# A change to a kernel

A Trainium2 kernel in raw Bass. Each change is traced through the code before it is run; then its result is given, and at the end why.

## The inputs

From the reference program:

~~~python
D_MODEL = 1024
BATCH = 1
SEQ = 256
DEPTH = 1
N_MIXERS = 2
EPS = 1e-5
CONV_WIDTH = 31
CONF_INNER = D_MODEL
SSM_EXPAND = 2
D_INNER = SSM_EXPAND * D_MODEL
SSM_HEAD_DIM = 64
SSM_HEADS = D_INNER // SSM_HEAD_DIM
SSM_GROUPS = 8
SSM_STATE = 128
SSM_CONV = 4
SSD_CHUNK = 128
SSM_CONV_DIM = D_INNER + 2 * SSM_GROUPS * SSM_STATE
SSM_IN_WIDTH = 2 * D_INNER + 2 * SSM_GROUPS * SSM_STATE + SSM_HEADS
N_EXPERTS = 32
TOP_K = 4
D_FF = D_MODEL
SWIGLU_LIMIT = 7.0
SWIGLU_ALPHA = 1.702
MOE_BLOCK = 256
kernel_name = 'hybrid_conformer_mamba2_moe_adaln'
~~~

## The kernel

This version passes the check below. Parts that the changes do not touch are left out, as marked.

~~~python
from contextlib import ExitStack
import concourse.bass as bass
from concourse import mybir
F32 = mybir.dt.float32
BF16 = mybir.dt.bfloat16
I32 = mybir.dt.int32
U32 = mybir.dt.uint32
ALU = mybir.AluOpType
ACT = mybir.ActivationFunctionType
AX = mybir.AxisListType
P = 128
EPS = 1e-5
LIMIT = 7.0
ALPHA = 1.702
TOP_K = 4
# ... lines 16 to 21 stand in the diff
PE_STEPS = 6
BLK = 32
def build_trunk(nc, x, c, ada_w, ada_b, mix_g, ffn_g, pw1_w, pw1_b, dw_w, dw_b, ln_g, ln_b,
                pw2_w, pw2_b, router_w, router_b, exp_w1, exp_b1, exp_w2, exp_b2, final_g, out):
    T, D = x.shape[1], x.shape[2]
    E = router_w.shape[2]
    F = exp_w2.shape[2]
    TAPS = dw_w.shape[1]
    PAD = TAPS - 1
    KT = D // P
    TT = T // P
    H = F // 2
# ... lines 34 to 45 left out
    with ctx:
        def sb(name, shape, dt=F32):
            return ctx.enter_context(nc.sbuf_tensor(name, shape, dt))
# ... lines 49 to 52 left out
        hT = sb("hT", [P, KT, T])
        acc = sb("acc", [P, TT, D])
        STEPS = (TAPS + SHIFTS - 1) // SHIFTS
        NB = P // BLK
# ... lines 57 to 59 left out
        UB = 8
# ... lines 61 to 63 left out
        hsplit = arena[:, 0:3 * TT * D // 2].bitcast(BF16).rearrange("p (a t d) -> p a t d", a=3, t=TT)
# ... lines 65 to 73 left out
        onehotT = sb("onehotT", [P, 2, TT, P])
# ... lines 75 to 83 left out
        actT = sb("actT", [P, 8, P])
# ... lines 85 to 92 left out
        ysb = sb("ysb", [P, 2, H])
# ... lines 94 to 99 left out
        b1s = sb("b1s", [3 * E, 2 * F], BF16)
        b1f = sb("b1f", [E, 2 * F])[:, :]
        b2f = sb("b2f", [P, H])
        g2half = sb("g2half", [P, H])
        g2full = sb("g2full", [P, D])
        rw = sb("rw", [P, KT, E])
        rb = sb("rb", [E, 1])
        ident = sb("ident", [P, P])
        mean_of = sb("mean_of", [P, P])
        ones_bf = sb("ones_bf", [P, P], BF16)
        before = sb("before", [P, P], BF16)
        pick = sb("pick", [P, 2, P])
# ... lines 112 to 118 stand in the diff
        top = sb("top", [P, TT, 8])
        topi = sb("topi", [P, TT, 8], U32)
        topf = sb("topf", [P, TT, TOP_K])
        negm = sb("negm", [P, TT])
        prob = sb("prob", [P, TT, TOP_K])
        psum4 = sb("psum4", [P, TT])
        rp4 = sb("rp4", [P, TT])
        gatek = sb("gatek", [P, TT, TOP_K])
        hits, gates4 = (flat[:, at:at + TT * TOP_K * E].rearrange("p (t k e) -> p t k e", t=TT, k=TOP_K)
                        for at in (D, D + TT * TOP_K * E))
# ... lines 129 to 131 left out
        over = sb("over", [P, E])
        wide = sb("wide", [P, E + 2], I32)
        extras = sb("extras", [P, 1], I32)
        slot = sb("slot", [P, TT, E + 2])
# ... lines 136 to 138 left out
        ranked = sb("ranked", [P, E])
# ... lines 140 to 145 left out
        over2 = sb("over2", [P, E])
        onehot_bf = sb("onehot_bf", [P, 2, TT, WIDE], BF16)
        bias_of = sb("bias_of", [3 * E, 2, WIDE], BF16)
# ... lines 149 to 157 left out
        bank = [ctx.enter_context(nc.psum_tensor(f"bank{n}", [P, 512], F32)) for n in range(8)]
        S_PS = [bank[6:8], bank[4:6]]
# ... lines 160 to 162 left out
        used = sem("chunks_used")
        s_const, s_const_v = sem("const_ready"), sem("const_v_ready")
# ... lines 165 to 185 left out
        g_clamped, sig_ready, act_ready, aT_done, aT_ready = (sem(n) for n in
            ("g_clamped", "sigmoid_ready", "act_ready", "act_turned", "actT_ready"))
        y_ready, sc_done, acc_done, u_clamped, mid_act = (sem(n) for n in
            ("y_ready", "scattered", "accumulated", "u_clamped", "glu_product"))
        s_fin2, s_gain = sem("final_scaled_1"), sem("gain_applied")
        s_xcol, x_sel, s_seq = sem("extra_columns"), sem("extra_selected"), sem("sequence_ready")
        s_sum, s_ssq, s_fr, s_fin, s_ff = sem("sum_ready"), sem("sumsq_ready"), sem("final_root"), sem("final_scaled"), sem("final_rstd")
        block = ctx.enter_context(nc.Block())
        C0, MG, FG, PB1, DB, LG, LB, PB2, AB = 0, 8, 16, 24, 40, 48, 56, 64, 72
        def w_slot(n):
            return ring[:, n % RING, :]
# ... lines 197 to 211 stand in the diff
            return 2 if m == WIDE else P // m
        def span(m):
            return D // parts(m)
        def up_to(m, n, r):
            return bank[2 * r + n][:, :] if m == WIDE else bank[n][m * r:m * r + m, 0:span(m)]
        @block.sync
        def _(sp):
# ... lines 219 to 221 left out
            for n, (what, k) in enumerate(stream):
                if n >= RING:
                    sp.wait_ge(used, n - RING + 1)
                dst = w_slot(n)
                if what == "ada":
                    src = ada_w[0, (k % KT) * P:(k % KT + 1) * P, k // KT * 2048:(k // KT + 1) * 2048]
                elif what == "pw1":
                    dst = dst.rearrange("p (h k n) -> p h k n", h=2, k=KT)
                    src = pw1_v[:, :, :, k * P:(k + 1) * P]
                else:
                    dst = dst.rearrange("p (k n) -> p k n", k=KT)
                    src = pw2_v[:, :, k * 256:(k + 1) * 256]
                sp.dma_start(dst, src).then_inc(landed[n % RING], 16)
                if n == RING - 1:
# ... lines 236 to 238 left out
                    sp.dma_start(g2full[:, :], ada_b[0, 5 * D:6 * D].partition_broadcast(P)).then_inc(s_g2b, 16)
                    sp.wait_ge(s_b2z, 1)
                    for r in range(2):
                        sp.dma_start(b2f[64 * r:64 * r + E, :], exp_b2[0, :, r * H:(r + 1) * H]).then_inc(s_g2b, 16)
            w1_rows = exp_w1[0].rearrange("e (k p) n -> e k p n", p=P)
            w2_rows = exp_w2[0].rearrange("e (q p a) n -> e q p (a n)", p=P, a=2)
            def expert(i, e):
                for q in range(NCH):
                    sp.wait_ge(used, i * NCH + (CH_EXP + q - RING + 1))
                    if q < KT:
                        dst = w_slot(q)
                        src = w1_rows[bass.ds(e, 1), q, :, :].rearrange("e p n -> (e p) n")
                    else:
                        dst = w_slot(q)
                        src = w2_rows[bass.ds(e, 1), q - KT, :, :].rearrange("e p n -> (e p) n")
                    sp.dma_start(dst, src).then_inc(landed[q], 16)
# ... lines 255 to 269 left out
        def _(pool):
            n = [0]
            def step(ins):
                n[0] += 1
                ins.then_inc(pool_s, 1)
            pool.memset(dwrow, 0.0).then_inc(s_pad, 1)
            pool.memset(b2f[:, :], 0.0).then_inc(s_b2z, 1)
            step(pool.memset(ident[:, :], 0.0))
            step(pool.memset(pick[:, :, :], 0.0))
            step(pool.memset(before[:, :], 1.0))
            pool.wait_ge(pool_s, 3)
            pool.affine_select(out=ident[:, :], in_=ident[:, :], compare_op=ALU.not_equal, fill=1.0,
                               base=0, pattern=[[-1, P]], channel_multiplier=1).then_inc(s_const, 1)
            for r in range(2):
                pool.affine_select(out=pick[:, r, :], in_=pick[:, r, :], compare_op=ALU.not_equal, fill=1.0,
                                   base=-(64 + 32 * r), pattern=[[0, P]], channel_multiplier=1).then_inc(s_const, 1)
            pool.affine_select(out=before[:, :], in_=before[:, :], compare_op=ALU.is_gt, fill=0.0,
                               base=0, pattern=[[1, P]], channel_multiplier=-1).then_inc(s_const, 1)
            pool.iota(iota_w[:, :], pattern=[[1, WIDE]], base=0, channel_multiplier=0,
                      allow_small_or_imprecise_dtypes=True).then_inc(s_const, 1)
# ... lines 290 to 295 stand in the diff
            pool.memset(ubuf, 0.0).then_inc(s_pad, 1)
            pool.memset(ushift, 0.0).then_inc(s_pad, 1)
            for b in (0, 2):
                t, d0 = b // 2, (b % 2) * 512
                pool.wait_ge(s_mid, b + 1)
                pool.tensor_tensor(hsplit[:, 2, t, d0:d0 + 512], rest[b], hsplit[:, 1, t, d0:d0 + 512],
                                   ALU.subtract).then_inc(s_lo, 1)
        @block.scalar
        def _(a):
            n = [0]
            def step(ins):
                n[0] += 1
                ins.then_inc(act_s, 1)
                return n[0]
            def row(v, at, k):
                a.dma_start(vrow[at:at + k, :], v.rearrange("(r b) -> r b", b=P)).then_inc(s_vec, 16)
            row(c[0], C0, 8)
# ... lines 313 to 328 left out
            a.activation(vcol[:, :], bank[0][:, 0:120], ACT.Copy).then_inc(v_vec, 1)
            a.wait_ge(v_vec, 1)
            a.activation(cact[:, :], vcol[:, C0:C0 + KT], ACT.Silu).then_inc(s_cact, 1)
            for b in range(2):
                a.wait_ge(p_x, b + 1)
                a.activation(xT[:, 2 * b:2 * b + 2, :], bank[2 + b][:, :].rearrange("p (k s) -> p k s", k=2),
                             ACT.Copy).then_inc(v_xa, 1)
# ... lines 336 to 346 left out
            def modrow_out(g):
                a.wait_ge(used, number["ada", g * KT + KT - 1] + 1)
                if g:
                    a.wait_ge(p_row, g)
                a.activation(modrow, bank[7 - g % 2][:, :], ACT.Copy).then_inc(s_row, 1)
# ... lines 352 to 366 left out
            for t in range(KT):
                a.wait_ge(used, number["pw1", t] + 1)
# ... lines 369 to 387 left out
            for m in range(KT):
                a.wait_ge(p_pw2, m // 2 + 1) if m % 2 == 0 else a.wait_ge(used, number["pw2", m // 2] + 1)
# ... lines 390 to 393 left out
                a.activation(glu[:, m % 2, :], bank[1 + m % 4][:, 0:T], ACT.Identity,
                             scale=modcol[:, 1, m:m + 1], bias=g1b[:, m:m + 1]).then_inc(s_y2, 1)
# ... lines 396 to 405 left out
            for b in range(4):
                t, d0 = b // 2, (b % 2) * 512
                a.wait_ge(p_x2, b + 1)
                a.activation(acc[:, t, d0:d0 + 512], bank[1 + b][:, :], ACT.Copy).then_inc(s_x2c, 1)
            a.dma_start(fng, final_g.partition_broadcast(P)).then_inc(s_fng, 16)
            def high(b):
                t, d0 = b // 2, (b % 2) * 512
                a.wait_ge(p_h2, b + 1)
                a.activation(hsplit[:, 0, t, d0:d0 + 512], bank[1 + b][:, :], ACT.Copy).then_inc(s_hi, 1)
# ... lines 415 to 418 left out
            for b in range(4):
                t, d0 = b // 2, (b % 2) * 512
                a.wait_ge(s_rest, b + 1)
                a.activation(hsplit[:, 1, t, d0:d0 + 512], rest[b], ACT.Copy).then_inc(s_mid, 1)
            a.wait_ge(s_negm, 1)
            for t in range(TT):
                a.activation(prob[:, t, :], top[:, t, 0:TOP_K], ACT.Exp, bias=negm[:, t:t + 1],
# ... lines 426 to 432 stand in the diff
                else:
                    a.activation(xg[:, b, :, 0:m], bank[4][:, 0:KT * m].rearrange("p (k s) -> p k s", k=KT),
                                 ACT.Copy).then_inc(xg_ready, 1)
            def oT_out(cnt, b):
                a.wait_ge(oT_done, cnt)
# ... lines 438 to 452 stand in the diff
            def item(it, j, ws):
                i, i2 = it * UNROLL, it * (2 * UNROLL) + 2 * j
                either(a, ws[j + 1], SIZES[j], lambda m: sigmoids(i2, m))
                either(a, ws[j + 2], SIZES[1 - j], lambda m: xg_out(i + (j + 2), 1 - j, m))
                oT_out(i + (j + 2), 1 - j)
                either(a, ws[j + 1], SIZES[j], lambda m: actT_out(i2, m))
# ... lines 459 to 465 stand in the diff
                for j in range(UNROLL):
                    item(it, j, ws)
            more = a.value_load(extras[0:1, 0:1], min_val=0, max_val=EXTRA)
            with a.If(more > 0):
                with a.Fori(0, more) as i:
                    xw = a.value_load(xwide[0:1, bass.ds(i, 1)], min_val=0, max_val=1)
                    oT_out(i + (E + 2), 0)
                    either(a, xw, REST, lambda m: xg_out(i + (E + 2), 0, m))
                    either(a, xw, REST, lambda m: sigmoids(i * 2 + 2 * E, m))
                    either(a, xw, REST, lambda m: actT_out(i * 2 + 2 * E, m))
            a.activation(fin[:, 0:1], eps[:, :], ACT.Sqrt).then_inc(s_fr, 1)
            for t in range(TT):
                a.wait_ge(acc_done, more * 2 + (2 * E + 2 + t))
                a.activation(ring[:, t, 0:D], acc[:, t, :], ACT.Square, accum_out=ssq[:, t:t + 1]).then_inc(s_ssq, 1)
                a.wait_ge(s_ssq, t + 1)
                a.wait_ge(s_fr, t + 1)
                a.activation(fin[:, t:t + 1], ssq[:, t:t + 1], ACT.Sqrt, scale=1.0 / D,
# ... lines 483 to 485 left out
            a.activation(acc[:, 0, :], fgain, ACT.Copy, scale=frstd[:, 0:1]).then_inc(s_fin, 1)
        @block.vector
        def _(v):
            n = [0]
            def step(ins):
                n[0] += 1
                ins.then_inc(dve, 1)
                return n[0]
            def link(ins):
                v.wait_ge(dve, step(ins))
# ... lines 496 to 501 stand in the diff
            step(v.memset(wide[:, :], 0))
            step(v.memset(seq[:, 0:1], 0))
            step(v.memset(seq[:, 1:2], 1))
            step(v.memset(seq[:, E + 1:E + 2], E + 1))
# ... lines 506 to 512 stand in the diff
            v.wait_ge(dve, n[0])
            step(v.memset(tie[:, 0:1], -float(E * E * E)))
            v.tensor_reduce(eye[:, :], ident[:, :].rearrange("p (j c) -> p c j", j=SHIFTS), AX.X, ALU.add
                            ).then_inc(s_eye, 1)
            for b in range(2):
                v.wait_ge(p_x, b + 3)
# ... lines 519 to 532 left out
            def modulation(g):
                v.wait_ge(p_row, g + 1)
                turned = bank[0][:, :].rearrange("p (q j r) -> p j q r", q=4, j=4)[:, :, :, 0]
                v.tensor_tensor(modcol[:, g, :].rearrange("p (j q) -> p j q", j=4), turned,
                                vcol[:, AB + 16 * g:AB + 16 * g + 16].rearrange("p (j q) -> p j q", j=4),
                                ALU.add).then_inc(s_mod, 1)
# ... lines 539 to 543 left out
            for k in range(KT):
                v.tensor_scalar(hT[:, k, :], hT[:, k, :], a1[:, k:k + 1], modcol[:, 0, k:k + 1],
                                ALU.mult, ALU.add).then_inc(s_h, 1)
# ... lines 547 to 553 left out
            def tap_weights(t):
                if t >= 2:
                    v.wait_ge(p_taps, t - 1)
                at = NB * (t % 4)
                v.tensor_tensor(taps_w[:, t % 2, 0:PE_STEPS, :, :],
                                wcol[:, t // 4, 0:PE_STEPS, at:at + NB].unsqueeze(3).to_broadcast([P, PE_STEPS, NB, BLK]),
                                eye[:, :].unsqueeze(1).unsqueeze(1).to_broadcast([P, PE_STEPS, NB, BLK]),
                                ALU.mult).then_inc(s_tapw, 1)
            def gated(t):
# ... lines 563 to 565 left out
                v.scalar_tensor_tensor(out=ubuf[:, t % 2, UB:UB + T], in0=bank[1 + t % 2][:, 0:T],
                                       scalar=vcol[:, PB1 + t:PB1 + t + 1], in1=glu[:, t % 2, :],
                                       op0=ALU.add, op1=ALU.mult).then_inc(s_u, 1)
# ... lines 569 to 576 left out
            def late_taps(t):
                last = [0, 0]
                for m in range(LATE):
                    side = m % 2
                    w = dwcol[:, t, m:m + 1]
                    at = UB + PE_STEPS * SHIFTS + m - PAD
# ... lines 583 to 593 left out
            def all_taps(t):
                v.wait_ge(p_taps, t + 1)
                v.tensor_tensor(conv[:, t, :], conv[:, t, :], bank[3 + t % 2][:, 0:T], ALU.add).then_inc(s_conv, 1)
            def sums(t):
# ... lines 598 to 602 left out
                else:
                    v.wait_ge(s_stat, t)
                    v.tensor_tensor(stat[:, 0:T], stat[:, 0:T], conv[:, t, :], ALU.add)
                    v.tensor_tensor(stat[:, T:2 * T], stat[:, T:2 * T], csq[:, t % 2, :], ALU.add).then_inc(s_stat, 1)
# ... lines 607 to 620 left out
            def centre(q):
                v.tensor_tensor(conv[:, 2 * q:2 * q + 2, :], conv[:, 2 * q:2 * q + 2, :],
                                over_tiles(bank[5][:, 0:T], 2), ALU.subtract).then_inc(s_cent, 1)
            v.wait_ge(p_st, 2)
            v.wait_ge(s_m2, 1)
            v.tensor_tensor(lnvar, bank[5][:, T:2 * T], lnvar, ALU.subtract).then_inc(s_var, 1)
# ... lines 627 to 632 left out
            for q in range(4):
                v.tensor_tensor(conv[:, 2 * q:2 * q + 2, :], conv[:, 2 * q:2 * q + 2, :],
                                over_tiles(rstd, 2), ALU.mult).then_inc(s_nrm, 1)
# ... lines 636 to 650 left out
            v.tensor_copy(b1s[0:E, :], b1f).then_inc(s_b1f, 1)
            v.wait_ge(s_b1f, 1)
            v.tensor_tensor(r1, b1f, b1s[0:E, :], ALU.subtract).then_inc(s_b1f, 1)
            v.wait_ge(s_b1f, 2)
            v.tensor_copy(b1s[E:2 * E, :], r1).then_inc(s_b1f, 1)
# ... lines 656 to 658 left out
            v.tensor_tensor(b1s[2 * E:3 * E, :], r1, mid, ALU.subtract).then_inc(s_b1f, 1)
            for m in range(KT):
                v.wait_ge(s_y2, m + 1)
                v.tensor_tensor(xT[:, m, :], xT[:, m, :], glu[:, m % 2, :], ALU.add).then_inc(s_x2, 1)
            v.wait_ge(s_x2, KT)
            rstd_out(3)
            for q in range(5):
                if q < 4:
                    v.tensor_tensor(hT[:, 2 * q:2 * q + 2, :], xT[:, 2 * q:2 * q + 2, :],
                                    over_tiles(rstd, 2), ALU.mult).then_inc(s_n2, 1)
                if q:
                    k = 2 * q - 1
                    v.wait_ge(s_n2, q)
                    v.tensor_scalar(hT[:, k, :], hT[:, k, :], a2[:, k:k + 1], modcol[:, 1, 8 + k:9 + k],
                                    ALU.mult, ALU.add).then_inc(s_h2v, 1)
            v.wait_ge(s_n2, 4)
            v.tensor_tensor(ysb[:, 0, :], b2f[:, :], g2half[:, :], ALU.mult).then_inc(y_ready, 1)
# ... lines 676 to 678 left out
            v.tensor_scalar(logT[:, :], bank[6][0:E, 0:T], rb[:, 0:1], None, ALU.add).then_inc(s_logT, 1)
# ... lines 680 to 684 left out
            v.tensor_scalar(negm[:, :], top[:, :, 0], -1.0, None, ALU.mult).then_inc(s_negm, 1)
# ... lines 686 to 695 left out
            def rest_of(b):
                t, d0 = b // 2, (b % 2) * 512
                v.wait_ge(s_hi, b + 1)
                v.tensor_tensor(rest[b], bank[1 + b][:, :], hsplit[:, 0, t, d0:d0 + 512], ALU.subtract
                                ).then_inc(s_rest, 1)
            def low(b):
                t, d0 = b // 2, (b % 2) * 512
                v.wait_ge(s_mid, b + 1)
                v.tensor_tensor(hsplit[:, 2, t, d0:d0 + 512], rest[b], hsplit[:, 1, t, d0:d0 + 512],
                                ALU.subtract).then_inc(s_lov, 1)
            rest_of(0)
            rest_of(1)
            v.wait_ge(p_pos, 1)
            link(v.scalar_tensor_tensor(out=slot[:, :, 1:E + 1], in0=bank[0][:, 0:TT * E].rearrange("p (t e) -> p t e", t=TT),
                                        scalar=1.0, in1=mask[:, :, :], op0=ALU.add, op1=ALU.mult))
            link(v.tensor_scalar(slot[:, :, 1:E + 1], slot[:, :, 1:E + 1], -1.0, None, ALU.add))
            counts = bank[0][:, TT * E:TT * E + E]
# ... lines 713 to 724 stand in the diff
                    v.tensor_scalar(onehot[:, b, t, :], iota, slot[:, t, bass.ds(e, 1)], None,
                                    ALU.is_equal).then_inc(sel_ready, 1)
                    v.tensor_scalar(onehot_bf[:, b, t, 0:m], iota[:, 0:m], slot[:, t, bass.ds(e, 1)], None,
                                    ALU.is_equal).then_inc(sel_ready, 1)
# ... lines 729 to 735 stand in the diff
            link(v.reciprocal(rp4[:, :], psum4[:, :]))
            for t in range(TT):
                step(v.tensor_scalar(gatek[:, t, :], prob[:, t, :], rp4[:, t:t + 1], None, ALU.mult))
            v.wait_ge(dve, n[0])
            for t in range(TT):
                step(v.tensor_tensor(gates4[:, t, :, :], hits[:, t, :, :],
                                     gatek[:, t, :].unsqueeze(2).to_broadcast([P, TOP_K, E]), ALU.mult))
            v.wait_ge(dve, n[0])
            link(v.tensor_reduce(gate[:, :, 1:E + 1], gates4[:, :, :, :].rearrange("p t k e -> p t e k"), AX.X,
                                 ALU.add))
            for t in range(TT):
                v.tensor_copy(gate4[:, t, bass.ds(0, 2, 2), :], gate[:, t, 1:E + 1].unsqueeze(1).to_broadcast([P, 2, E])
                              ).then_inc(s_gate, 1)
            v.wait_ge(p_gT, 1)
            v.tensor_copy(onehotT[:, 1, :, :], bank[7][:, 0:T].rearrange("p (t c) -> p t c", t=TT)).then_inc(s_gT, 1)
            def accumulate(i2, at, t):
                v.wait_ge(sc_done, i2 + t + 1)
                for r in range(2):
                    ins = v.scalar_tensor_tensor(out=acc[:, t, r * H:(r + 1) * H], in0=S_PS[t][r][:, :],
                                                 scalar=gate[:, t, bass.ds(at, 1)],
# ... lines 756 to 763 stand in the diff
                    v.tensor_scalar(u_lim[h][:, 0:c], u_ps, LIMIT, -LIMIT, ALU.min, ALU.max).then_inc(u_clamped, 1)
# ... lines 765 to 779 stand in the diff
                    v.tensor_tensor(ysb[:, 0, :], bank[2][:, :], g2half[:, :], ALU.mult).then_inc(y_ready, 1)
            def item(it, j, ws, es):
                i2 = it * (2 * UNROLL) + 2 * j
                ch = it * (UNROLL * NCH) + (CH_EXP + NCH * j)
                def select_next(m):
                    v.wait_ge(used, ch - 4)
                    select(es[j + 2], 1 - j, m)
                either(v, ws[j + 2], SIZES[1 - j], select_next)
                for t in range(TT):
                    accumulate(i2, es[j], t)
                def middle(m):
                    v.wait_ge(used, ch + KT)
                    activations(i2, m)
                    v.wait_ge(used, ch + NCH)
                    y_out(m)
                either(v, ws[j + 1], SIZES[j], middle)
            v.wait_ge(dve, n[0])
            for r in range(E // 8):
                at = slice(8 * r, 8 * r + 8)
                link(v.max(ranked[:, at], key[:, :]))
# ... lines 800 to 810 stand in the diff
            link(v.tensor_reduce(extra_n[:, :], over[:, :], AX.X, ALU.add))
            v.tensor_copy(extras[:, :], extra_n[:, :]).then_inc(s_seq, 1)
            v.wait_ge(s_x2c, 4)
            v.tensor_copy(negm[:, 0:1], eps[:, :]).then_inc(acc_done, 1)
            link(v.tensor_scalar(first[:, :], iota_e[:, :], -1.0, float(E), ALU.mult, ALU.add))
            link(v.scalar_tensor_tensor(out=first[:, :], in0=over2[:, :], scalar=2.0 * E, in1=first[:, :],
                                        op0=ALU.mult, op1=ALU.add))
            link(v.tensor_tensor(first[:, :], first[:, :], over[:, :], ALU.mult))
            link(v.max(order[:, :], first[:, :]))
            link(v.tensor_scalar(orderw[:, :], order[:, :], 2.0 * E, None, ALU.is_gt))
            v.tensor_copy(xwide[:, :], orderw[0:1, :]).then_inc(s_seq, 1)
            link(v.scalar_tensor_tensor(out=order[:, :], in0=orderw[:, :], scalar=-2.0 * E, in1=order[:, :],
                                        op0=ALU.mult, op1=ALU.add))
# ... lines 824 to 830 stand in the diff
            with v.Fori(0, E // UNROLL) as it:
                ws = widths(v, it)
                es = [v.value_load(seq[0:1, bass.ds(it * UNROLL + j, 1)], min_val=0, max_val=E + 1)
                      for j in range(UNROLL + 2)]
                for j in range(UNROLL):
                    item(it, j, ws, es)
            last_e = v.value_load(seq[0:1, E:E + 1], min_val=0, max_val=E + 1)
            for t in range(TT):
                accumulate(2 * E, last_e, t)
            more = v.value_load(extras[0:1, 0:1], min_val=0, max_val=EXTRA)
            with v.If(more > 0):
                with v.Fori(0, more) as i:
                    e = v.value_load(eidx[0:1, bass.ds(i, 1)], min_val=0, max_val=E - 1)
                    xw = v.value_load(xwide[0:1, bass.ds(i, 1)], min_val=0, max_val=1)
                    def chosen(m):
                        v.wait_ge(s_xcol, i + 1)
                        select(E + 1, 0, m)
                    def up_done(m):
                        v.wait_ge(used, i * NCH + (CH_EXP + E * NCH + KT))
                        activations(i * 2 + 2 * E, m)
                    def down_done(m):
                        v.wait_ge(used, i * NCH + (CH_EXP + E * NCH + NCH))
# ... lines 853 to 857 left out
                    either(v, xw, REST, up_done)
                    either(v, xw, REST, down_done)
                    for t in range(TT):
                        accumulate(i * 2 + (2 * E + 2), e + 1, t)
                    v.wait_ge(acc_done, i * 2 + (2 * E + 5))
                    v.tensor_copy(most[:, :], eps[:, :]).then_inc(x_sel, 1)
                    v.wait_ge(x_sel, i + 1)
            with v.Else():
                v.wait_ge(acc_done, 2 * E + 3)
            v.wait_ge(s_fng, 16)
            v.tensor_tensor(fgain, acc[:, 0, :], fng, ALU.mult).then_inc(s_gain, 1)
            for t in range(TT):
                v.wait_ge(s_fr, t + 2)
                v.reciprocal(frstd[:, t:t + 1], fin[:, t:t + 1]).then_inc(s_ff, 1)
            v.wait_ge(s_ff, TT)
            v.scalar_tensor_tensor(out=acc[:, 1, :], in0=acc[:, 1, :], scalar=frstd[:, 1:2], in1=fng,
                                   op0=ALU.mult, op1=ALU.mult).then_inc(s_fin2, 1)
# ... lines 875 to 881 stand in the diff
                    ins = tr(bank[2 + k // 2][:, (k % 2) * T + t * P:(k % 2) * T + (t + 1) * P],
                             acc[:, t, k * P:(k + 1) * P], ident[:, :])
                if k % 2:
                    ins.then_inc(p_x, 1)
            pe.wait_ge(s_vec, 16 * 9)
            tr(bank[0][:, 0:120], vrow[0:120, :], ident[0:120, 0:120]).then_inc(p_vec, 1)
            def mean(b, src, k):
                return mm(bank[b][:, 0:T], mean_of[:, :], src[:, k, :], start=(k == 0), stop=(k == KT - 1))
# ... lines 890 to 895 left out
            def ada(kk):
# ... lines 897 to 904 left out
                ins.then_inc(used, 1)
# ... lines 906 to 936 left out
            for t in range(KT):
# ... lines 938 to 948 left out
                ins.then_inc(used, 1)
# ... lines 950 to 957 left out
            mm(bank[5][:, :], mean_of[:, :], stat, start=True, stop=True).then_inc(p_st, 1)
# ... lines 959 to 975 left out
            second_y.then_inc(used, 1)
            for m in range(2, KT):
# ... lines 978 to 989 left out
                ins.then_inc(used if m % 2 else p_pw2, 1)
# ... lines 991 to 1005 left out
            for t in range(TT):
                ins = tr(bank[7][:, t * E:(t + 1) * E], logT[:, t * P:(t + 1) * P], ident[0:E, 0:E])
            ins.then_inc(p_log2, 1)
            for b in range(4):
                t, d0 = b // 2, (b % 2) * 4
                pe.wait_ge(s_x2c, b + 1)
                for k in range(4):
                    ins = tr(bank[1 + b][:, k * P:(k + 1) * P], hT[:, d0 + k, t * P:(t + 1) * P], ident[:, :])
# ... lines 1014 to 1016 left out
            mm(pos[:, 0:E], before[:, :], mask_bf[:, 0, :], start=True, stop=True)
            mm(pos[:, E:2 * E], ones_bf[:, :], mask_bf[:, 0, :], start=True, stop=False)
            mm(pos[:, E:2 * E], before[:, :], mask_bf[:, 1, :], start=False, stop=True)
            mm(pos[:, 2 * E:3 * E], ones_bf[:, :], mask_bf[:, 0, :], start=True, stop=False)
            mm(pos[:, 2 * E:3 * E], ones_bf[:, :], mask_bf[:, 1, :], start=False, stop=True).then_inc(p_pos, 1)
            def turn_onehot(b):
                for t in range(TT):
# ... lines 1024 to 1029 stand in the diff
                        for t in range(TT):
                            ins = mm(bank[4 + k // per][:, k % per * m:(k % per + 1) * m],
                                     hsplit[:, part, t, k * P:(k + 1) * P], onehot_bf[:, b, t, 0:m],
                                     start=(part == 0 and t == 0), stop=(part == 2 and t == TT - 1))
                ins.then_inc(xg_done, 1)
# ... lines 1035 to 1042 stand in the diff
                    ins.then_inc(sc_done, 1)
            def arrived(i, q):
# ... lines 1045 to 1055 stand in the diff
                        for r in range(parts(m)):
# ... lines 1057 to 1094 stand in the diff
                either(pe, cur, SIZES[j], first)
                pe.wait_ge(s_seq, 1)
                after = class_at(it * UNROLL + (j + 2))
                pe.wait_ge(y_ready, i + 1)
# ... lines 1099 to 1105 stand in the diff
                turn_onehot(1 - b)
                pe.wait_ge(xg_ready, i + 2)
                either(pe, cur, SIZES[j], lambda m: down(i, i2, m))
                return after
            pe.wait_ge(s_tab, 1)
            w0 = pe.value_load(wide[0:1, 1:2], min_val=0, max_val=1)
            pe.wait_ge(sel_ready, 5)
# ... lines 1113 to 1119 stand in the diff
            ins.then_inc(p_gT, 1)
            with pe.Fori(0, E // UNROLL) as it:
                prev, cur = class_at(it * UNROLL), class_at(it * UNROLL + 1)
                for j in range(UNROLL):
                    prev, cur = cur, item(it, j, prev, cur)
            pe.wait_ge(s_seq, 4)
            wl = pe.value_load(wide[0:1, E:E + 1], min_val=0, max_val=1)
            more = pe.value_load(extras[0:1, 0:1], min_val=0, max_val=EXTRA)
# ... lines 1128 to 1130 left out
            pe.wait_ge(acc_done, 2 * E + 1)
            either(pe, wl, SIZES[1], lambda m: scatter(1, m))
            with pe.If(more > 0):
                with pe.Fori(0, more) as i:
                    xw = pe.value_load(xwide[0:1, bass.ds(i, 1)], min_val=0, max_val=1)
                    pe.wait_ge(sel_ready, i * 5 + 5 * (E + 2))
                    pe.wait_ge(acc_done, i * 2 + (2 * E + 3))
# ... lines 1138 to 1166 left out
~~~

## The check

Each version is built for the chip and then run in the instruction-level simulator with its race detector on. The run must end, and the outputs must be finite and agree with the reference within bounds. A version can fail by a data race, a semaphore race, a deadlock, NaN or inf, wrong values, a read of memory that it has not written, or a refusal by the build. The simulator fills memory that was never written with NaN and refuses most reads of bytes that still belong to an earlier tile.

## Change 1, to the kernel above

~~~diff
--- before.py
+++ after.py
@@ -16,6 +16,7 @@
 SMALL = 32
 MIDDLE = 64
 WIDE = 128
+LARGE = WIDE + SMALL
 RING = 12
 UNROLL = 2
 SHIFTS = 4
@@ -112,7 +113,16 @@
         iota_s = sb("iota_s", [P, P // SMALL, SMALL])
         iota_m = sb("iota_m", [P, P // MIDDLE, MIDDLE])
         iota_w = sb("iota_w", [P, WIDE])
+        iota_r = sb("iota_r", [P, P // SMALL, SMALL])
         iota_e = sb("iota_e", [P, E])
+        room = sb("room", [P, E])
+        levels = sb("levels", [P, E])
+        late_act = sb("late_act", [P, 2 * P])
+        onehot_rbf = sb("onehot_rbf", [P, TT, SMALL], BF16)
+        hflat = hT[:, :, :].rearrange("p k s -> p (k s)")
+        onehot_r, onehotT_r, actT_r = (hflat[:, 2 * n * P:2 * n * P + 2 * P].rearrange("p (t c) -> p t c", t=2) for n in range(3))
+        xg_r = hflat[:, 6 * P:8 * P].rearrange("p (k s) -> p k s", k=KT)
+        g_lim_r, u_lim_r, ysb_r = hflat[:, 8 * P:10 * P], hflat[:, 10 * P:12 * P], hflat[:, 12 * P:16 * P]
         eps = sb("eps", [P, 1])
         logT = sb("logT", [E, T])
         logit = sb("logit", [P, TT, E])
@@ -197,15 +207,22 @@
         def chunk_in(n):
             return landed[n % RING], 16 * (n // RING + 1)
         def widths(eng, it):
-            return [eng.value_load(wide[0:1, bass.ds(it * UNROLL + j, 1)], min_val=0, max_val=1)
+            return [eng.value_load(wide[0:1, bass.ds(it * UNROLL + j, 1)], min_val=0, max_val=2)
                     for j in range(UNROLL + 2)]
-        SIZES = [(MIDDLE, WIDE), (SMALL, MIDDLE)]
+        SIZES = [(MIDDLE, WIDE, LARGE), (SMALL, MIDDLE)]
+        FIRST = (MIDDLE, WIDE)
         REST = (SMALL, WIDE)
         TOPS = E // 2 - 1
         THIRD = TOPS // 3
         def either(eng, is_wide, sizes, emit):
             with eng.If(is_wide > 0):
-                emit(sizes[1])
+                if len(sizes) > 2:
+                    with eng.If(is_wide > 1):
+                        emit(sizes[2])
+                    with eng.Else():
+                        emit(sizes[1])
+                else:
+                    emit(sizes[1])
             with eng.Else():
                 emit(sizes[0])
         def parts(m):
@@ -290,6 +307,8 @@
             pool.iota(iota_m[:, :, :], pattern=[[0, P // MIDDLE], [1, MIDDLE]], base=0, channel_multiplier=0,
                       allow_small_or_imprecise_dtypes=True).then_inc(s_const, 1)
             pool.iota(iota_s[:, :, :], pattern=[[0, P // SMALL], [1, SMALL]], base=0, channel_multiplier=0,
+                      allow_small_or_imprecise_dtypes=True).then_inc(s_const, 1)
+            pool.iota(iota_r[:, :, :], pattern=[[0, P // SMALL], [1, SMALL]], base=WIDE, channel_multiplier=0,
                       allow_small_or_imprecise_dtypes=True).then_inc(s_const, 1)
             pool.iota(iota_e[:, :], pattern=[[1, E]], base=0, channel_multiplier=0,
                       allow_small_or_imprecise_dtypes=True).then_inc(s_const, 1)
@@ -426,7 +445,10 @@
                              accum_out=psum4[:, t:t + 1]).then_inc(s_prob, 1)
             def xg_out(cnt, b, m):
                 a.wait_ge(xg_done, cnt)
-                if m == WIDE:
+                if m == LARGE:
+                    a.activation(xg_r, bank[7][:, 0:2 * P].rearrange("p (k s) -> p k s", k=KT), ACT.Copy)
+                    a.activation(onehotT_r, bank[7][:, 2 * P:4 * P].rearrange("p (t s) -> p t s", t=TT), ACT.Copy)
+                if m >= WIDE:
                     a.activation(xg[:, b, 0:4, :], bank[4][:, :].rearrange("p (k s) -> p k s", k=4), ACT.Copy)
                     a.activation(xg[:, b, 4:8, :], bank[5][:, :].rearrange("p (k s) -> p k s", k=4),
                                  ACT.Copy).then_inc(xg_ready, 1)
@@ -438,15 +460,19 @@
                 a.activation(onehotT[:, b, :, :], bank[6][:, 0:TT * P].rearrange("p (t s) -> p t s", t=TT),
                              ACT.Copy).then_inc(oT_ready, 1)
             def sigmoids(i2, m):
-                c = 4 * m
+                c = 4 * min(m, WIDE)
                 for h in range(2):
                     a.wait_ge(g_clamped, i2 + (h + 1))
+                    if m == LARGE and h:
+                        a.activation(late_act[:, :], g_lim_r, ACT.Sigmoid, scale=ALPHA)
                     a.activation(act[:, h * c:(h + 1) * c], g_lim[h][:, 0:c], ACT.Sigmoid,
                                  scale=ALPHA).then_inc(sig_ready, 1)
             def actT_out(i2, m):
-                q = KT * m // WIDE // 2
+                q = KT * min(m, WIDE) // WIDE // 2
                 for h in range(2):
                     a.wait_ge(aT_done, i2 + (h + 1))
+                    if m == LARGE and h:
+                        a.activation(actT_r, bank[7][:, 0:2 * P].rearrange("p (a s) -> p a s", a=2), ACT.Copy)
                     a.activation(actT[:, q * h:q * h + q, :],
                                  bank[5 - h][:, 0:q * P].rearrange("p (q s) -> p q s", q=q),
                                  ACT.Copy).then_inc(aT_ready, 1)
@@ -459,7 +485,7 @@
             a.wait_ge(s_tab, 1)
             w0 = a.value_load(wide[0:1, 1:2], min_val=0, max_val=1)
             oT_out(1, 0)
-            either(a, w0, SIZES[0], lambda m: xg_out(1, 0, m))
+            either(a, w0, FIRST, lambda m: xg_out(1, 0, m))
             a.wait_ge(s_seq, 4)
             with a.Fori(0, E // UNROLL) as it:
                 ws = widths(a, it)
@@ -496,6 +522,8 @@
             step(v.memset(ones_bf[:, :], 1.0))
             step(v.memset(mean_of[:, :], 1.0 / D))
             step(v.memset(slot[:, :, :], -1.0))
+            link(v.memset(room[:, :], float(LARGE)))
+            step(v.memset(room[:, 0:1], float(WIDE)))
             link(v.memset(gate[:, :, :], 0.0))
             step(v.memset(bsel[:, :], 0.0))
             step(v.memset(gate[:, :, 0:1], 1.0))
@@ -506,7 +534,7 @@
             v.memset(eps[:, :], EPS).then_inc(s_const_v, 1)
             v.wait_ge(dve, n[0])
             v.wait_ge(s_const_v, 1)
-            v.wait_ge(s_const, 8)
+            v.wait_ge(s_const, 9)
             for b in range(3):
                 step(v.tensor_copy(bsel[E * b:E * b + E, 1:E + 1], ident[0:E, 0:E]))
             step(v.tensor_scalar(tie[:, :], iota_e[:, :], -1.0, float(E - 1), ALU.mult, ALU.add))
@@ -713,12 +741,20 @@
             v.tensor_scalar(wide[:, 1:2], counts[:, 0:1], float(MIDDLE), None, ALU.is_gt).then_inc(s_tab, 1)
             step(v.scalar_tensor_tensor(out=key[:, :], in0=counts, scalar=float(E), in1=tie[:, :],
                                         op0=ALU.mult, op1=ALU.add))
-            step(v.tensor_scalar(over[:, :], counts, float(WIDE), None, ALU.is_gt))
-            step(v.tensor_scalar(over2[:, :], counts, float(WIDE + SMALL), None, ALU.is_gt))
+            step(v.tensor_tensor(over[:, :], counts, room[:, :], ALU.is_gt))
+            step(v.scalar_tensor_tensor(out=over2[:, :], in0=counts, scalar=float(-SMALL), in1=room[:, :],
+                                        op0=ALU.add, op1=ALU.is_gt))
             rest_of(2)
             rest_of(3)
             v.wait_ge(s_tab, 1)
             def select(e, b, m):
+                if m == LARGE:
+                    m = WIDE
+                    later = iota_r[:, :, :].rearrange("p a s -> p (a s)")
+                    for t in range(TT):
+                        v.tensor_scalar(onehot_r[:, t, :], later, slot[:, t, bass.ds(e, 1)], None, ALU.is_equal)
+                        v.tensor_scalar(onehot_rbf[:, t, :], later[:, 0:SMALL], slot[:, t, bass.ds(e, 1)], None,
+                                        ALU.is_equal)
                 iota = {SMALL: iota_s[:, :, :].rearrange("p a s -> p (a s)"), WIDE: iota_w[:, :],
                         MIDDLE: iota_m[:, :, :].rearrange("p a s -> p (a s)")}[m]
                 for t in range(TT):
@@ -729,7 +765,7 @@
                 v.tensor_copy(bias_of[:, b, 0:m], bsel[:, bass.ds(e, 1)].to_broadcast([3 * E, m])
                               ).then_inc(sel_ready, 1)
             w0 = v.value_load(wide[0:1, 1:2], min_val=0, max_val=1)
-            either(v, w0, SIZES[0], lambda m: select(1, 0, m))
+            either(v, w0, FIRST, lambda m: select(1, 0, m))
             low(1)
             low(3)
             v.wait_ge(s_prob, TT)
@@ -756,8 +792,12 @@
                                                  in1=acc[:, t, r * H:(r + 1) * H], op0=ALU.mult, op1=ALU.add)
                 ins.then_inc(acc_done, 1)
             def activations(i2, m):
+                large, m = m == LARGE, min(m, WIDE)
                 c = 4 * m
                 for h in range(2):
+                    if large and h:
+                        v.tensor_scalar(g_lim_r, bank[7][:, 0:2 * P], LIMIT, None, ALU.min)
+                        v.tensor_scalar(u_lim_r, bank[7][:, 2 * P:4 * P], LIMIT, -LIMIT, ALU.min, ALU.max)
                     g_ps, u_ps = (bank[2 * h + n][:, :] if m == WIDE else bank[n][:, h * c:(h + 1) * c] if m == MIDDLE
                                   else bank[n][:, bass.ds(h, c, 2)] for n in range(2))
                     v.tensor_scalar(g_lim[h][:, 0:c], g_ps, LIMIT, None, ALU.min).then_inc(g_clamped, 1)
@@ -765,15 +805,21 @@
                 for h in range(2):
                     v.wait_ge(u_clamped, i2 + (h + 1))
                     v.wait_ge(g_clamped, i2 + (h + 1))
+                    if large and h:
+                        v.scalar_tensor_tensor(out=u_lim_r, in0=u_lim_r, scalar=1.0, in1=g_lim_r, op0=ALU.add, op1=ALU.mult)
                     v.scalar_tensor_tensor(out=u_lim[h][:, 0:c], in0=u_lim[h][:, 0:c], scalar=1.0,
                                            in1=g_lim[h][:, 0:c], op0=ALU.add, op1=ALU.mult).then_inc(mid_act, 1)
                 for h in range(2):
                     v.wait_ge(mid_act, i2 + (h + 1))
                     v.wait_ge(sig_ready, i2 + (h + 1))
+                    if large and h:
+                        v.tensor_tensor(late_act[:, :], late_act[:, :], u_lim_r, ALU.mult)
                     v.tensor_tensor(act[:, h * c:(h + 1) * c], act[:, h * c:(h + 1) * c], u_lim[h][:, 0:c],
                                     ALU.mult).then_inc(act_ready, 1)
             def y_out(m):
-                if m == WIDE:
+                if m == LARGE:
+                    v.tensor_tensor(ysb_r, bank[5][:, :], g2half[:, :], ALU.mult)
+                if m >= WIDE:
                     v.tensor_tensor(ysb[:, 0, :], bank[2][:, :], g2full[:, 0:H], ALU.mult)
                     v.tensor_tensor(ysb[:, 1, :], bank[3][:, :], g2full[:, H:], ALU.mult).then_inc(y_ready, 1)
                 else:
@@ -800,11 +846,17 @@
                 link(v.max_index(ranked_e[:, at], ranked[:, at], key[:, :]))
                 if r < E // 8 - 1:
                     link(v.match_replace(key[:, :], ranked[:, at], key[:, :], -float(E * E * E * E)))
+            link(v.tensor_scalar(levels[:, :], ranked[:, :], E * (MIDDLE + 1) - 0.5, None, ALU.is_gt))
+            link(v.scalar_tensor_tensor(out=levels[:, :], in0=ranked[:, :], scalar=E * (WIDE + 1) - 0.5,
+                                        in1=levels[:, :], op0=ALU.is_gt, op1=ALU.add))
             for where, ranks, most_rows in ((slice(3, E + 1, 6), slice(THIRD, 2 * THIRD), MIDDLE),
                                             (slice(5, E + 1, 6), slice(0, THIRD), MIDDLE),
                                             (slice(7, E + 1, 6), slice(2 * THIRD, TOPS), MIDDLE),
                                             (slice(2, E + 1, 2), slice(TOPS, E - 1), SMALL)):
-                step(v.tensor_scalar(wide[:, where], ranked[:, ranks], E * (most_rows + 1) - 0.5, None, ALU.is_gt))
+                if most_rows == MIDDLE:
+                    step(v.tensor_copy(wide[:, where], levels[:, ranks]))
+                else:
+                    step(v.tensor_scalar(wide[:, where], ranked[:, ranks], E * (most_rows + 1) - 0.5, None, ALU.is_gt))
                 step(v.tensor_scalar(seq[:, where], ranked_e[:, ranks], 1.0, None, ALU.add))
                 step(v.tensor_copy(nexte[0:1, slice(where.start - 1, E, where.step)], ranked_e[0:1, ranks]))
             v.tensor_copy(most[:, :], eps[:, :]).then_inc(s_seq, 1)
@@ -824,7 +876,8 @@
             v.tensor_scalar(eidx[:, :], order[0:1, :], -1.0, float(E), ALU.mult, ALU.add).then_inc(s_seq, 1)
             v.wait_ge(s_seq, 4)
             def prepare_extra(e):
-                step(v.tensor_scalar(slot[:, :, E + 1:E + 2], slot[:, :, bass.ds(e + 1, 1)], float(-WIDE), None, ALU.add))
+                step(v.tensor_scalar(slot[:, :, E + 1:E + 2], slot[:, :, bass.ds(e + 1, 1)], room[:, bass.ds(e, 1)], None,
+                                     ALU.subtract))
                 v.tensor_copy(bsel[:, E + 1:E + 2], bsel[:, bass.ds(e + 1, 1)]).then_inc(s_xcol, 1)
             v.wait_ge(dve, n[0])
             v.wait_ge(acc_done, 1)
@@ -875,7 +928,7 @@
         @block.tensor
         def _(pe):
             mm, tr = pe.matmul, pe.transpose
-            pe.wait_ge(s_const, 8)
+            pe.wait_ge(s_const, 9)
             pe.wait_ge(s_x, 16)
             for k in range(KT):
                 for t in range(TT):
@@ -1024,6 +1077,15 @@
                     ins = tr(bank[6][:, t * P:(t + 1) * P], onehot[:, b, t, :], ident[:, :])
                 ins.then_inc(oT_done, 1)
             def gather(b, m):
+                if m == LARGE:
+                    m = WIDE
+                    for k in range(KT):
+                        for part in range(3):
+                            for t in range(TT):
+                                mm(bank[7][:, k * SMALL:(k + 1) * SMALL], hsplit[:, part, t, k * P:(k + 1) * P],
+                                   onehot_rbf[:, t, :], start=(part == 0 and t == 0), stop=(part == 2 and t == TT - 1))
+                    for t in range(TT):
+                        tr(bank[7][:, (2 + t) * P:(3 + t) * P], onehot_r[:, t, :], ident[:, :])
                 per = 512 // m
                 for k in range(KT):
                     for part in range(3):
@@ -1035,8 +1097,11 @@
             def scatter(b, m):
                 for t in range(TT):
                     for r in range(2):
-                        if m == WIDE:
-                            ins = mm(S_PS[t][r][:, :], onehotT[:, b, t, :], ysb[:, r, :], start=True, stop=True)
+                        if m >= WIDE:
+                            ins = mm(S_PS[t][r][:, :], onehotT[:, b, t, :], ysb[:, r, :], start=True, stop=(m == WIDE))
+                            if m == LARGE:
+                                ins = mm(S_PS[t][r][:, :], onehotT_r[64 * r:64 * r + 64, t, :],
+                                         ysb_r[64 * r:64 * r + 64, :], start=False, stop=True)
                         else:
                             ins = mm(S_PS[t][r][:, :], onehotT[64 * r:64 * r + 64, b, t, :],
                                      ysb[64 * r:64 * r + 64, 0, :], start=True, stop=True)
@@ -1045,11 +1110,26 @@
                 pe.wait_ge(landed[q], i * 16 + 16 * (CH_EXP // RING + 1))
                 return w_slot(q)
             def up_bias(b, m):
+                m = min(m, WIDE)
                 for n in range(2):
                     for r in range(parts(m)):
                         at = n * F + r * span(m)
                         mm(up_to(m, n, r), bias_of[:, b, 0:m], b1s[:, at:at + span(m)], start=True, stop=False)
+            def quarter(w, r):
+                return w.rearrange("p (n f) -> p n f", n=2)[:, :, r * 2 * P:(r + 1) * 2 * P]
+            def up_later(k, wk):
+                for r in range(4):
+                    ins = mm(bank[7][SMALL * r:SMALL * r + SMALL, :], xg_r[:, k, :], quarter(wk, r),
+                             start=False, stop=(k == KT - 1))
+                return ins
             def up(i, b, m, ks):
+                large, m = m == LARGE, min(m, WIDE)
+                if large and ks[0]:
+                    for r in range(4):
+                        mm(bank[7][SMALL * r:SMALL * r + SMALL, :], bias_of[:, b, 0:SMALL], quarter(b1s[:, :], r),
+                           start=True, stop=False)
+                    for k in range(ks[0]):
+                        up_later(k, w_slot(k)).then_inc(used, 1)
                 for k in ks:
                     wk = arrived(i, k)
                     for n in range(2):
@@ -1057,38 +1137,50 @@
                             at = n * F + r * span(m)
                             ins = mm(up_to(m, n, r), xg[:, b, k, 0:m], wk[:, at:at + span(m)],
                                      start=False, stop=(k == KT - 1))
-                    ins.then_inc(used, 1)
+                    if large and ks[0]:
+                        ins = up_later(k, wk)
+                    if ks[0] or not large:
+                        ins.then_inc(used, 1)
             def down(i, i2, m):
+                large, m = m == LARGE, min(m, WIDE)
                 q = KT * m // WIDE // 2
                 for h in range(2):
                     pe.wait_ge(act_ready, i2 + (h + 1))
+                    if large and h:
+                        for a in range(2):
+                            tr(bank[7][:, a * P:(a + 1) * P], late_act[:, bass.ds(a, P, 2)], ident[:, :])
                     for n in range(q):
                         ins = tr(bank[5 - h][:, n * P:(n + 1) * P], act[:, bass.ds((h * q + n - n % 2) * P + n % 2, P, 2) if q > 1 else slice(h * P, h * P + P)],
                                  ident[:, :])
                     ins.then_inc(aT_done, 1)
-                pe.wait_ge(aT_ready, i2 + 1)
+                pe.wait_ge(aT_ready, i2 + (2 if large else 1))
                 for f in range(KT):
-                    if f == q:
+                    if f == q and not large:
                         pe.wait_ge(aT_ready, i2 + 2)
                     wk = arrived(i, KT + f // 2) if f % 2 == 0 else wk
                     at = f // (2 * q) * m
                     sides = 2 if m == SMALL else 1
                     row = m * (f % sides)
                     for r in range(2):
+                        columns = wk[:, f % 2 * D + r * H:f % 2 * D + (r + 1) * H]
                         dst = bank[2 + r][:, :] if m == WIDE else bank[2][64 * r + row:64 * r + row + m, :]
-                        ins = mm(dst, actT[:, f % (2 * q), at:at + m], wk[:, f % 2 * D + r * H:f % 2 * D + (r + 1) * H],
-                                 start=(f < sides), stop=(f >= KT - sides))
+                        ins = mm(dst, actT[:, f % (2 * q), at:at + m], columns, start=(f < sides), stop=(f >= KT - sides))
+                    if large:
+                        for r in range(2):
+                            row = 64 * r + SMALL * (f % 2)
+                            ins = mm(bank[5][row:row + SMALL, :], actT_r[:, f % 2, f // 2 * SMALL:(f // 2 + 1) * SMALL],
+                                     wk[:, f % 2 * D + r * H:f % 2 * D + (r + 1) * H], start=(f < 2), stop=(f >= KT - 2))
                     if f % 2:
                         ins.then_inc(used, 1)
             def class_at(at):
-                return pe.value_load(wide[0:1, bass.ds(at, 1)], min_val=0, max_val=1)
+                return pe.value_load(wide[0:1, bass.ds(at, 1)], min_val=0, max_val=2)
             def item(it, j, prev, cur):
                 i, i2, b = it * UNROLL, it * (2 * UNROLL) + 2 * j, j
                 i = i + j
                 pe.wait_ge(xg_ready, i + 1)
                 pe.wait_ge(oT_ready, i + 1)
                 def first(m):
-                    if m == WIDE:
+                    if m >= WIDE:
                         pe.wait_ge(y_ready, i + 1)
                     up_bias(b, m)
                     up(i, b, m, range(2))
@@ -1099,7 +1191,11 @@
                 pe.wait_ge(s_gT, 1)
                 pe.wait_ge(acc_done, i2 + 1)
                 either(pe, prev, SIZES[1 - j], lambda m: scatter(1 - b, m))
-                either(pe, cur, SIZES[j], lambda m: up(i, b, m, range(2, KT)))
+                def others(m):
+                    if m == LARGE:
+                        pe.wait_ge(acc_done, i2 + 2)
+                    up(i, b, m, range(2, KT))
+                either(pe, cur, SIZES[j], others)
                 pe.wait_ge(sel_ready, i * 5 + 10)
                 pe.wait_ge(acc_done, i2 + 3)
                 either(pe, after, SIZES[1 - j], lambda m: gather(1 - b, m))
@@ -1113,7 +1209,7 @@
             turn_onehot(0)
             pe.wait_ge(s_lo, 2)
             pe.wait_ge(s_lov, 2)
-            either(pe, w0, SIZES[0], lambda m: gather(0, m))
+            either(pe, w0, FIRST, lambda m: gather(0, m))
             pe.wait_ge(s_gate, TT)
             for t in range(TT):
                 ins = tr(bank[7][:, t * P:(t + 1) * P], gate4[:, t, :, :].rearrange("p r e -> p (r e)"), ident[:, :])
~~~

### Trace

1. The diff, hunk by hunk.
- `LARGE` = 160. New SBUF: `iota_r`, `room`, `levels`, `late_act`, `onehot_rbf`, about 2 KB per partition. Seven views go over `hT`.
- `widths`, `SIZES`, `FIRST`, `either`: a class 2 and a nested If.
- Pool: one more iota on `s_const`; both printed waits go from 8 to 9.
- ACT: `xg_out`, `sigmoids`, `actT_out` gain bank 7 reads.
- DVE: `room`, `over`, `over2`, `select`, `activations`, `y_out`, `levels`, `prepare_extra`.
- PE: `gather`, `scatter`, `up_bias`, `up`, `down`, `class_at`, `first`, `others`, using banks 7 and 5.

2. `hT` holds KT*T = 2048 fp32 columns. The views are 0:256, 256:512, 512:768 (three by n), `xg_r` 768:1024, `g_lim_r` 1024:1280, `u_lim_r` 1280:1536, `ysb_r` 1536:2048. They are disjoint and fill it exactly. Is the old `hT` still read? Its last printed reads are the PE transposes into `bank[1 + b]`; `rest_of(3)` waits on `s_hi`, which ACT raises after `p_h2`. DVE runs it before any loop `select`, so the first write into the views comes later.

3. Constants. `s_const`: ident 1, pick 2, before 1, then iota_w, m, s, r, e: 9. `iota_r` with base 128 gives 128..159 four times. `room` is set to 160 behind a `link`, then column 0 to 128; the next `link` on `gate` waits for both.

4. Classes. Can an even position get 2? `SIZES[1]` positions take the `is_gt` branch, 0 or 1. Odd positions 3..31 are 5+5+5 = TOPS 15 ranks and copy `levels`. A count of 65 gives a key of at least 2080 > 2079.5, and a count of 129 at least 4128 > 4127.5, so the levels are 0, 1, 2. Expert 0 has `tie` -32768, ranks last and stays at position 1 with `wide[1]` 0 or 1. `FIRST` and `room[0]` = 128 agree with that. Rank 15 above 64 would need 16*65 = 1040 > 1024 assignments, so MIDDLE is enough there.

5. Overflow. `over` = counts > room; `over2` = counts-32 > room. Rows past 160 start at zero after `room[:, bass.ds(e, 1)]` is subtracted, at most 96 of them, and for expert 0 at most 128. REST covers both. Non-members at -1 stay negative.

6. The nested If in `either`: can the outer Else bind wrongly? The extras loop of `with v.If(more > 0):` already contains `either` Ifs and Elses before `with v.Else():`, the same nesting. All arms must also raise the same counts, tested below.

7. `used` in `up`. LARGE, ks = 0,1: `ks[0] or not large` is 0, so no increments. ks = 2..7: bias, then `up_later(0)`, `up_later(1)` raise 2, then six more: 8. Slots 0 and 1 therefore stay unreleased until their second reading. Does this deadlock? `select_next` waits `ch - 4`, the previous item's eighth chunk, already counted. `accumulate` needs `sc_done`, from `scatter`, which PE issues before `others`. The new `acc_done, i2 + 2` wait: acc_done starts at 1 and reaches i2+2 after accumulate t=0 of this item, which needs only sc_done i2+1. For i2=4 that is 6, met after the first of that item's two accumulates. No cycle.

8. Bank 7 through a LARGE item (always j=0). `S_PS[0]` is banks 6 and 7; t=0's accumulate has read both when acc_done is i2+2, so `up_later` may write. DVE reads bank 7 after `used, ch + KT`, whose last increment is on `up_later(7)`. The next class, `after`, is `SIZES[1]`, so its gather uses bank 4 only. The `late_act` transposes into bank 7 follow `act_ready, i2 + 2`, after DVE's clamps. ACT copies them out before the second `aT_ready`, and `pe.wait_ge(aT_ready, i2 + (2 if large else 1))` covers that. The next writer is `scatter` in item j=1, behind it on PE.

9. Bank 7 as gather target (item j=1): PE waits `acc_done, i2 + 3`, both accumulates done. ACT copies `xg_r` and `onehotT_r` out before `xg_ready`; the next item waits `xg_ready, i + 1` before its scatter writes bank 7. Eight gather groups open one after another in disjoint columns; each finishes before the next start, so the bit clearing the Trainium skill's PSUM page describes does no harm. `up_later`'s four open groups lie in four separate quadrants, which that page calls independent.

10. Bank 5 as the second y. The h=0 transposes land in bank 5 and ACT copies them; waiting for aT_ready i2+2 includes that. The late y is written, then read by `ysb_r` before `y_ready`. `S_PS[1]` is banks 4 and 5; the next scatter follows `pe.wait_ge(y_ready, i + 1)`. Ordered.

11. Buffer reuse. `onehot_r` and `onehot_rbf` are single: DVE rewrites them one iteration later after `used, ch - 4`, which PE reaches after the earlier gather. They are written ahead of the five `sel_ready` increments. `bias_of[b]` is reread in `others`; its next overwrite waits for this item's eighth `used`. `onehotT_r` is read by scatter in item j=1, before that item's gather and the ACT copy behind its `xg_done`. `ysb_r` is rewritten only after later `sc_done` counts, and `actT_r` only after a later `aT_done`.

12. The activation chain. `g_lim_r` and `u_lim_r` are written before the h=1 increments of `g_clamped` and `u_clamped`; DVE waits both at i2+2 before the in-place product. ACT writes `late_act` before its second `sig_ready`, and the DVE multiply waits that and `mid_act`. Each increment is on a following instruction of a FIFO engine.

13. Values. `quarter(wk, r)` yields g and u for features 256r..256r+255, 512 columns, on rows 32r. Transposing every second column from a gives partition p = feature 256r+2p+a. `w2_rows` puts row 256q+2p+a at chunk q, half a; the down matmul uses `f % 2` and `f // 2` alike. Even and odd f sum in rows 64r and 64r+32, and `iota_r`'s repeats make `onehotT_r[64 * r:64 * r + 64]` add both. `g2half` scales half r on rows 64r.., as for SMALL. Starts f<2 and stops f>=6 fit.

14. Legality. Is the 2x256 moving operand acceptable against a 512-column output? Both hold 512 elements, and the output is one bank; the Trainium skill does not state a shape rule for the builder. Out partitions 0/32/64/96 are allowed column tiles. In `scatter` a K=128 matmul is followed by a K=64 one into the same bank. Can they overlap as different row tiles? The K=128 one occupies every row group, including the K=64 one's rows, so they are not disjoint row tiles. Each new DVE op has at most one PSUM input. DVE and ACT write only SBUF in the new lines.

15. Weighing. No fault was met. The riskiest new access is `up_later` writing bank 7 while an accumulate might still read it; `pe.wait_ge(acc_done, i2 + 2)` closes it. Left: the moving operand's shape, the unseen space total and unprinted users of `hT`. The forecast is a pass.

Verdict before the run: it passes the check (chance of passing: 82 in 100).

### Result

The version passed the check. It also gave the right result on a Trainium2 chip.

## Why change 1 passed

A near version failed with a data race:

~~~text
PsumBankConflict: PSUM bank conflict (core 0): DVE READ(bank0) and the earlier PE WRITE(bank0) both use PSUM bank 0, partitions 0-31, and nothing orders them: the earlier instruction is PE instruction #1372 and engine DVE is only synchronized with PE instructions through #1363.
Prior Instruction I-3684 :  PE Matmult wait:S[landed0]>=R[PE_tmp_3681] out=[dt.float32@bank0_set:[[512, 32], [1, 256]]] in=[dt.float32@ring_set:[[24576, 128], [1, 256]], dt.float32@xg_set+1024:[[2048, 128], [1, 32]]] start_tensor_calc=False stop_tensor_calc=False tile_size=(128, 32) tile_position=(0, 0) 
[cut]
~~~

From that version to this one:

~~~diff
--- before.py
+++ after.py
@@ -819,5 +819,5 @@
             def y_out(m):
                 if m == LARGE:
-                    v.tensor_tensor(ysb_r, bank[0][:, :], g2half[:, :], ALU.mult)
+                    v.tensor_tensor(ysb_r, bank[5][:, :], g2half[:, :], ALU.mult)
                 if m >= WIDE:
                     v.tensor_tensor(ysb[:, 0, :], bank[2][:, :], g2full[:, 0:H], ALU.mult)
@@ -1169,5 +1169,5 @@
                         for r in range(2):
                             row = 64 * r + SMALL * (f % 2)
-                            ins = mm(bank[0][row:row + SMALL, :], actT_r[:, f % 2, f // 2 * SMALL:(f // 2 + 1) * SMALL],
+                            ins = mm(bank[5][row:row + SMALL, :], actT_r[:, f % 2, f // 2 * SMALL:(f // 2 + 1) * SMALL],
                                      wk[:, f % 2 * D + r * H:f % 2 * D + (r + 1) * H], start=(f < 2), stop=(f >= KT - 2))
                     if f % 2:
~~~

The easiest place to break is the bank holding a LARGE item's late y: DVE still reads it after `down` while PE goes on to the next item. The next item, at j=1, runs `first` at SMALL or MIDDLE. It waits for `y_ready` only `if m >= WIDE`, so its bias and first two chunks go at once into banks 0 and 1. Bank 5 is outside that set. PE next writes it in `scatter`, through `S_PS[1]`, after `pe.wait_ge(y_ready, i + 1)`. DVE issues the `ysb_r` multiply before the multiply that raises `y_ready`, so that wait covers the read.

The near version kept late y in bank 0. Its PE write has `out` of 32 partitions by 256 columns in bank0, a wait on `landed0`, and `xg_set+1024`: the SMALL `up` of chunk 0 with b=1. The message does not name the DVE instruction; it is likely `v.tensor_tensor(ysb_r, bank[0][:, :], ...)`, since only the bank in that read and its producing matmul differs between versions.

The message and the Trainium skill's PSUM page agree on the rule: two engines on one bank and quadrant must be ordered. Before late y, bank 5 holds the h=0 transposes; the `aT_ready` wait at i2 + 2 covers ACT's copy of them.

The trace in hindsight. The forecast was right. Step 10 decided it: late y is read before `y_ready`, and the next bank 5 write follows `pe.wait_ge(y_ready, i + 1)`. It did not mention that `first` at SMALL or MIDDLE skips that wait.

Step 1 is false in "`sigmoids` ... gain bank 7 reads": the new line in `sigmoids` reads `g_lim_r`, an SBUF view of `hT`.

Step 15 ranked bank 7 and `up_later` as riskiest; the near run broke at the late y's bank instead. The build and run settle step 14's 2x256 moving operand and the unseen space total. Step 2's closing of `hT` rested partly on left-out lines; the run showed no conflict there.

To carry over. When a new result is parked in a PSUM bank across an item boundary, list the next item's PE writes in every size branch and check which come before the wait on the reader.
